# Projection weights: paired hi/lo weight tiles in one SBUF pool, with a DRAM cache of the split weights reloaded through the gpsimd DMA queue

A Trainium2 kernel in Tile, reviewed for correctness before it was run.

## The reference

~~~python
import math
import jax, jax.numpy as jnp
from jax import lax
import numpy as np
D_MODEL = 1024
BATCH = 1
SEQ = 2048
DEPTH = 1
DEC_BATCH = 8
DEC_SEQ = 4
PAST_LEN = 16384
PAGE_SIZE = 128
A_HEAD_DIM = 64
A_HEADS = D_MODEL // A_HEAD_DIM
A_WIDTH = A_HEADS * A_HEAD_DIM
A_DECAY_LORA = 64
A_ICL_LORA = 64
A_GN_EPS = 64e-5
B_HEADS = 4
B_QK_DIM = D_MODEL // 8
B_V_DIM = 2 * B_QK_DIM
B_QK_WIDTH = B_HEADS * B_QK_DIM
B_V_WIDTH = B_HEADS * B_V_DIM
RET_CHUNK = 128
ROPE_BASE = 10000.0
LN_EPS = 1e-5
SHIFT_WIDTH = 3 * A_WIDTH + A_DECAY_LORA + A_ICL_LORA
IN_SPLITS = (A_WIDTH, A_WIDTH, A_WIDTH, A_DECAY_LORA, A_ICL_LORA,
             A_WIDTH,
             B_QK_WIDTH, B_QK_WIDTH, B_V_WIDTH, B_V_WIDTH,
             D_MODEL, D_MODEL)
IN_WIDTH = sum(IN_SPLITS)
DEEPNORM_ALPHA = (2.0 * DEPTH) ** 0.25
DEEPNORM_BETA = (8.0 * DEPTH) ** -0.25
kernel_name = 'rwkv7_retention_gated_hybrid_step'
def _split(p, sizes):
    out, o = [], 0
    for s in sizes:
        out.append(p[..., o:o + s])
        o += s
    return out
def _norm(x, eps):
    xf = x.astype(jnp.float32)
    m = jnp.mean(xf, axis=-1, keepdims=True)
    v = jnp.mean(jnp.square(xf - m), axis=-1, keepdims=True)
    return ((xf - m) * lax.rsqrt(v + eps)).astype(x.dtype)
def _rotary(x, pos):
    half = x.shape[-1] // 2
    theta = 1.0 / (ROPE_BASE ** jnp.linspace(0.0, 1.0, half, dtype=jnp.float32))
    ang = pos[:, None] * theta[None, :]
    cos = jnp.cos(ang)[None, :, None, :].astype(x.dtype)
    sin = jnp.sin(ang)[None, :, None, :].astype(x.dtype)
    x1, x2 = x[..., :half], x[..., half:]
    return jnp.concatenate([x1 * cos - x2 * sin, x1 * sin + x2 * cos], axis=-1)
def _rwkv7_recurrence(s0, r, w, k, v, kk, a):
    def step(s, inp):
        r_t, w_t, k_t, v_t, kk_t, a_t = inp
        s_kk = jnp.einsum('nhvk,nhk->nhv', s, kk_t)
        s = (s * w_t[:, :, None, :] - s_kk[..., None] * (kk_t * a_t)[:, :, None, :]
             + v_t[..., None] * k_t[:, :, None, :])
        return s, jnp.einsum('nhvk,nhk->nhv', s, r_t)
    xs = tuple(jnp.swapaxes(t, 0, 1) for t in (r, w, k, v, kk, a))
    s, y = lax.scan(step, s0, xs)
    return s, jnp.swapaxes(y, 0, 1)
def _retention_chunk(s, q, k, v, log_gamma):
    L = q.shape[2]
    idx = jnp.arange(L, dtype=jnp.float32)
    diff = idx[:, None] - idx[None, :]
    decay = jnp.exp(jnp.maximum(diff, 0.0)[None] * log_gamma[:, None, None]) * (diff >= 0)[None]
    scores = jnp.einsum('nhid,nhjd->nhij', q, k) * decay[None]
    inner = jnp.einsum('nhij,nhje->nhie', scores, v)
    cross = jnp.einsum('nhid,nhde->nhie', q, s) * jnp.exp((idx[None, :] + 1.0) * log_gamma[:, None])[None, :, :, None]
    k_dec = k * jnp.exp((L - 1.0 - idx)[None, :] * log_gamma[:, None])[None, :, :, None]
    s_new = s * jnp.exp(L * log_gamma)[None, :, None, None] + jnp.einsum('nhjd,nhje->nhde', k_dec, v)
    return s_new, inner + cross
def _retention(s0, q, k, v):
    n, t = q.shape[0], q.shape[1]
    log_gamma = jnp.log1p(-jnp.exp2(-5.0 - jnp.arange(B_HEADS, dtype=jnp.float32)))
    L = RET_CHUNK if t % RET_CHUNK == 0 else t
    nc = t // L
    def blocks(z):
        return z.reshape(n, nc, L, B_HEADS, z.shape[-1]).transpose(1, 0, 3, 2, 4)
    def body(s, qkv):
        return _retention_chunk(s, qkv[0], qkv[1], qkv[2], log_gamma)
    s, o = lax.scan(body, s0, (blocks(q), blocks(k), blocks(v)))
    return s, o.transpose(1, 0, 3, 2, 4).reshape(n, t, B_HEADS, B_V_DIM)
def _layer(x, c, shift_prev, s_wkv, s_ret, pos0,
           w_ada, b_ada, w_in, mu_shift, w0, w_decay_up, a0, w_icl_up, k_k, k_a, r_k,
           gn_a_gain, gn_a_bias, w_out, ln_gain, ln_bias):
    n, t, _ = x.shape
    dt = x.dtype
    ada = jax.nn.silu(c) @ w_ada + b_ada
    shift_c, scale_c, gate_c = _split(ada, (D_MODEL, D_MODEL, D_MODEL))
    u = x * (1.0 + scale_c[:, None, :]) + shift_c[:, None, :]
    proj = u @ w_in
    p_sh = proj[..., :SHIFT_WIDTH]
    prev = jnp.concatenate([shift_prev[:, None, :].astype(dt), p_sh[:, :-1]], axis=1)
    p_mix = p_sh + (prev - p_sh) * mu_shift
    new_shift = p_sh[:, -1]
    r, k, v, wd, ad = _split(p_mix, IN_SPLITS[:5])
    z_a, q_b, k_b, v_b, z_b, g_a, g_b = _split(proj[..., SHIFT_WIDTH:], IN_SPLITS[5:])
    w_log = -jax.nn.softplus(-(w0 + jnp.tanh(wd) @ w_decay_up)) - 0.5
    decay = jnp.exp(-jnp.exp(w_log.astype(jnp.float32)))
    a = jax.nn.sigmoid(a0 + ad @ w_icl_up)
    hs = (n, t, A_HEADS, A_HEAD_DIM)
    kk = (k * k_k).reshape(hs).astype(jnp.float32)
    kk = kk / jnp.maximum(jnp.sqrt(jnp.sum(kk * kk, axis=-1, keepdims=True)), 1e-12)
    k_mod = k * (1.0 + (a - 1.0) * k_a)
    f32 = lambda z: z.reshape(hs).astype(jnp.float32)
    r_h, k_h, v_h, a_h = f32(r), f32(k_mod), f32(v), f32(a)
    s_wkv_new, y_a = _rwkv7_recurrence(s_wkv.astype(jnp.float32), r_h, decay.reshape(hs), k_h, v_h, kk, a_h)
    y_a = _norm(y_a, A_GN_EPS).reshape(n, t, A_WIDTH).astype(dt) * gn_a_gain + gn_a_bias
    bonus = (jnp.sum(r_h * k_h * r_k.astype(jnp.float32), axis=-1, keepdims=True) * v_h).reshape(n, t, A_WIDTH)
    o_a = (y_a + bonus.astype(dt)) * jax.nn.silu(z_a)
    pos = jnp.arange(t, dtype=jnp.float32) + pos0
    q_h = _rotary(q_b.reshape(n, t, B_HEADS, B_QK_DIM), pos).astype(jnp.float32)
    k_hb = _rotary(k_b.reshape(n, t, B_HEADS, B_QK_DIM), pos).astype(jnp.float32) * (B_QK_DIM ** -0.5)
    v_hb = v_b.reshape(n, t, B_HEADS, B_V_DIM).astype(jnp.float32)
    s_ret_new, y_b = _retention(s_ret.astype(jnp.float32), q_h, k_hb, v_hb)
    o_b = _norm(y_b, LN_EPS).reshape(n, t, B_V_WIDTH).astype(dt) * jax.nn.silu(z_b)
    merged = jax.nn.sigmoid(g_a) * o_a + jax.nn.sigmoid(g_b) * o_b
    sub = merged @ w_out
    y = _norm(DEEPNORM_ALPHA * x + gate_c[:, None, :] * sub, LN_EPS) * ln_gain + ln_bias
    return y, new_shift, s_wkv_new, s_ret_new
def setup_inputs(seed: int = 0) -> dict:
    key = jax.random.key(seed)
    ks = jax.random.split(key, 24)
    def nrm(k, shape, s):
        return jax.random.normal(k, shape, jnp.float32) * s
    col_scale = np.ones((IN_WIDTH,), np.float32)
    col_scale[2 * A_WIDTH:3 * A_WIDTH] = DEEPNORM_BETA
    vb0 = SHIFT_WIDTH + A_WIDTH + 2 * B_QK_WIDTH
    col_scale[vb0:vb0 + B_V_WIDTH] = DEEPNORM_BETA
    w0_base = jnp.tile(jnp.linspace(-6.5, -1.5, A_HEAD_DIM, dtype=jnp.float32), A_HEADS)
    return {
        'x_prompt': nrm(ks[0], (BATCH, SEQ, D_MODEL), 1.0),
        'x_sample': nrm(ks[1], (DEC_BATCH, DEC_SEQ, D_MODEL), 1.0),
        'c_prompt': nrm(ks[2], (BATCH, D_MODEL), 1.0),
        'c_sample': nrm(ks[3], (DEC_BATCH, D_MODEL), 1.0),
        'state_shift': nrm(ks[4], (DEPTH, DEC_BATCH, SHIFT_WIDTH), 1.0),
        'state_wkv': nrm(ks[5], (DEPTH, DEC_BATCH, A_HEADS, A_HEAD_DIM, A_HEAD_DIM), 1.0),
        'state_ret': nrm(ks[6], (DEPTH, DEC_BATCH, B_HEADS, B_QK_DIM, B_V_DIM), 0.3),
        'w_ada': nrm(ks[7], (DEPTH, D_MODEL, 3 * D_MODEL), 0.5 * D_MODEL ** -0.5),
        'b_ada': nrm(ks[8], (DEPTH, 3 * D_MODEL), 0.01),
        'w_in': nrm(ks[9], (DEPTH, D_MODEL, IN_WIDTH), D_MODEL ** -0.5) * jnp.asarray(col_scale),
        'mu_shift': jax.random.uniform(ks[10], (DEPTH, SHIFT_WIDTH), jnp.float32),
        'w0': w0_base[None, :] + nrm(ks[11], (DEPTH, A_WIDTH), 0.1),
        'w_decay_up': nrm(ks[12], (DEPTH, A_DECAY_LORA, A_WIDTH), 0.5 * A_DECAY_LORA ** -0.5),
        'a0': nrm(ks[13], (DEPTH, A_WIDTH), 0.1),
        'w_icl_up': nrm(ks[14], (DEPTH, A_ICL_LORA, A_WIDTH), A_ICL_LORA ** -0.5),
        'k_k': 0.85 + nrm(ks[15], (DEPTH, A_WIDTH), 0.02),
        'k_a': 1.0 + nrm(ks[16], (DEPTH, A_WIDTH), 0.02),
        'r_k': nrm(ks[17], (DEPTH, A_HEADS, A_HEAD_DIM), 0.1),
        'gn_a_gain': 1.0 + nrm(ks[18], (DEPTH, A_WIDTH), 0.02),
        'gn_a_bias': nrm(ks[19], (DEPTH, A_WIDTH), 0.01),
        'w_out': nrm(ks[20], (DEPTH, D_MODEL, D_MODEL), DEEPNORM_BETA * D_MODEL ** -0.5),
        'ln_gain': 1.0 + nrm(ks[21], (DEPTH, D_MODEL), 0.02),
        'ln_bias': nrm(ks[22], (DEPTH, D_MODEL), 0.01),
    }
def reference(x_prompt, x_sample, c_prompt, c_sample, state_shift, state_wkv, state_ret,
              w_ada, b_ada, w_in, mu_shift, w0, w_decay_up, a0, w_icl_up, k_k, k_a, r_k,
              gn_a_gain, gn_a_bias, w_out, ln_gain, ln_bias):
    h_p, h_s = x_prompt, x_sample
    sh_p, wkv_p, ret_p, sh_s, wkv_s, ret_s = [], [], [], [], [], []
    dt_p = x_prompt.dtype
    for l in range(DEPTH):
        params = (w_ada[l], b_ada[l], w_in[l], mu_shift[l], w0[l], w_decay_up[l], a0[l], w_icl_up[l],
                  k_k[l], k_a[l], r_k[l], gn_a_gain[l], gn_a_bias[l], w_out[l], ln_gain[l], ln_bias[l])
        zero_shift = jnp.zeros((BATCH, SHIFT_WIDTH), dt_p)
        zero_wkv = jnp.zeros((BATCH, A_HEADS, A_HEAD_DIM, A_HEAD_DIM), jnp.float32)
        zero_ret = jnp.zeros((BATCH, B_HEADS, B_QK_DIM, B_V_DIM), jnp.float32)
        h_p, s1, s2, s3 = _layer(h_p, c_prompt, zero_shift, zero_wkv, zero_ret, 0, *params)
        h_s, t1, t2, t3 = _layer(h_s, c_sample, state_shift[l], state_wkv[l], state_ret[l], PAST_LEN, *params)
        sh_p.append(s1.astype(dt_p))
        wkv_p.append(s2.astype(dt_p))
        ret_p.append(s3.astype(dt_p))
        sh_s.append(t1.astype(state_shift.dtype))
        wkv_s.append(t2.astype(state_wkv.dtype))
        ret_s.append(t3.astype(state_ret.dtype))
    return (h_p, h_s, jnp.stack(sh_p), jnp.stack(wkv_p), jnp.stack(ret_p),
            jnp.stack(sh_s), jnp.stack(wkv_s), jnp.stack(ret_s))
_drawn_inputs = setup_inputs
def setup_inputs(seed=0):
    import zlib
    import numpy as np
    out = dict(_drawn_inputs(seed))
    spreads = {}
    factors = {'r_k': 16.858,
     'gn_a_gain': 168.984,
     'gn_a_bias': 200.0,
     'ln_gain': 7.498,
     'ln_bias': 42.397}
    for name, (base, spread) in spreads.items():
        noise = np.random.default_rng([zlib.crc32(name.encode()), seed]).standard_normal(out[name].shape)
        drawn = base * np.exp(spread * noise) if base else spread * noise
        out[name] = __import__('jax').numpy.asarray(drawn.astype(out[name].dtype))
    for name, factor in factors.items():
        out[name] = (out[name] * factor).astype(out[name].dtype)
    return out
~~~

## The kernel before

This version passed the check below.

Parts that the change does not touch are left out, as marked.

~~~python
import heapq
import math
from contextlib import ExitStack
import numpy as np
import concourse.bass as bass
import concourse.tile as tile
from concourse import mybir
F32 = mybir.dt.float32
F32R = mybir.dt.float32r
F16 = mybir.dt.float16
I32 = mybir.dt.int32
AF = mybir.ActivationFunctionType
ALU = mybir.AluOpType
AX = mybir.AxisListType
PSUM = bass.MemoryType.PSUM
DRAM = bass.MemoryType.DRAM
MUL, ADD, SUB, MAX = ALU.mult, ALU.add, ALU.subtract, ALU.max
D = 1024
NK = D // 128
SEG = 512
JT = 256
C = JT // 64
HD = 64
NPAIR = 8
NH_B = 4
NDEC = 8
TDEC = 4
ND = NDEC * TDEC
PAST = 16384
SHW = 3200
NSB = SHW // 128
ALPHA = 2.0 ** 0.25
LN_EPS = 1e-5
GN_EPS = 64e-5
CDEC = math.exp(-0.5)
LN2 = math.log(2.0)
NWR, NWH, NWL, NFX, ND3, NT3, NT2, NT5 = 4, 4, 4, 4, 7, 2, 6, 11
GRP = 1000
STAY = 1.5
WIN = 1000
AHEAD = 1000000
NOB = 1
ORDER = "G0 A D P0 R G1 S O M0 P1 M1"
LAST = "P0 P1 R G0 G1 S O M0 M1"
DL = 2.55
FIRST = 24, 41, 57, 0, 8
HU = 0
WARM = 0
AH = (((0,0),(1,0)),((2,0),),((3,0),),((4,0),),((0,1),(1,1)),((2,1),),((3,1),),((4,1),))
RUN = 2
RWIN = 3000
UPO = 700
JBN = 3, 2, 2, 2, 2
JB=dict(zip(("AR", "W", "UV", "BT", "Z"), JBN))
NPP,NSM = 3,3
VOFF = {}
# ... lines 57 to 60 left out
NVEC = _o
COFF = {}
# ... lines 63 to 68 left out
NCST = _o
def _gammas():
    return np.log1p(-np.exp2(-5.0 - np.arange(NH_B, dtype=np.float32))).astype(np.float64)
def host_constants(seq):
# ... lines 73 to 81 left out
    put("ma", np.tile(np.concatenate([strict, incl], 1), (2, 1)))
# ... lines 83 to 88 left out
    levels = np.tile(np.concatenate(lev, 1), (2, 1)).astype(f)
# ... lines 90 to 94 left out
    put("scan", np.tile(sm.reshape(1, -1), (128, 1)))
# ... lines 96 to 106 left out
    put("md", np.tile(md, (4, 1)))
# ... lines 108 to 113 left out
    put("sq", np.tile(oh, (4, 1)))
    put("sq32", np.tile(oh.T.reshape(1, -1), (128, 1)))
# ... lines 116 to 128 left out
def host_layout(x_prompt, x_sample, c_prompt, c_sample, state_shift, state_wkv, state_ret, w_ada, b_ada, w_in,
                mu_shift, w0, w_decay_up, a0, w_icl_up, k_k, k_a, r_k, gn_a_gain, gn_a_bias, w_out, ln_gain, ln_bias):
    ac = np.ascontiguousarray
    A = np.asarray
# ... lines 133 to 188 left out
_PSTRIDE = 1 << 24
MARG = 0
_LAT = {"PE": {None: 0.20, "PE": 0.0}, "ACT": {None: 0.16, "PE": 0.25 + MARG, "ACT": 0.13}, "DVE": {None: 0.14, "PE": 0.25 + MARG},
        "POOL": {None: 0.08, "PE": 0.20 + MARG}}
_ZERO = np.zeros(1, np.int8)
class View:
# ... lines 195 to 199 left out
    def _new(self, v, op, dt=None):
        return View(self.t, v, self.ops + (op,), dt or self.dt)
    def __getitem__(self, ix):
        if isinstance(ix, tuple) and len(ix) > 1 and isinstance(ix[0], int):
            raise IndexError("partition index")
# ... lines 205 to 209 left out
    def broadcast_to(self, shape):
        return self._new(np.broadcast_to(self.v, shape), lambda a: a.broadcast_to(shape))
    def rearrange(self, pat, **kw):
        left, right = (self._terms(x) for x in pat.split("->"))
        size = dict(kw)
# ... lines 215 to 256 left out
class VTile:
    def __init__(self, tag, shape, dt, name, whole):
# ... lines 259 to 266 left out
        self.nops = 0
        self.first = self.last = None
        self.placed = False
        self.free_at = 0.0
        self.reads, self.writes = [], []
        self.view = View(self, v, (), dt)
class Tag:
    def __init__(self, pool, tag, bufs, psum):
        self.pool, self.tag, self.bufs, self.psum = pool, tag, bufs, psum
        self.order, self.next = [], 0
        self.free = [0.0] * bufs
        self.waiting = []
        self.live = set()
    def prepare(self):
        ends, self.conc = [], []
        for i, t in enumerate(self.order):
            t.idx = i
            while ends and ends[0] < t.first.num:
                heapq.heappop(ends)
            heapq.heappush(ends, t.last.num)
            self.conc.append(len(ends))
        self.need = max(self.conc)
        assert self.need <= self.bufs, (self.pool.name, self.tag, self.need)
        self.conc = np.array(self.conc)
    def fits(self, t):
        if not self.free:
            return False
        if t.idx == self.next:
            return True
        ahead = sorted([i for i in self.live if i > self.next] + [t.idx])
        j, n = self.next, len(ahead)
        for i in ahead:
            if i > j:
                if n + int(self.conc[j:i].max()) > self.bufs:
                    return False
                j = i
            n -= 1
            if i >= t.idx:
                break
        return True
    def place(self, t):
        self.live.add(t.idx)
        t.placed = True
        while self.next < len(self.order) and self.order[self.next].placed:
            self.next += 1
        return self.free.pop(0)
    def release(self, t):
        self.live.discard(t.idx)
        self.free.append(t.free_at)
        self.free.sort()
class VPool:
# ... lines 318 to 320 left out
    def tile(self, shape, dt, tag=None, name=None, bufs=None):
        key = tag or name
        if key not in self.tags:
            self.tags[key] = Tag(self, key, bufs or self.bufs, self.space is PSUM)
        t = VTile(self.tags[key], list(shape), dt, name or key, self.space is PSUM)
        return t.view
class Op:
    __slots__ = ("eng", "after", "fn", "succ", "npred", "ready", "new", "tiles", "prio", "sig", "num", "occ", "lat", "start", "name", "lab")
_OUTS = ("out", "out_")
_INS = ("in_", "in0", "in1", "lhsT", "rhs", "bias", "scale", "scalar", "scalar1", "scalar2", "identity", "data0", "data1")
class Eng:
    def __init__(self, plan, name):
        self.plan, self.name = plan, name
    def __getattr__(self, method):
        def call(*a, **kw):
            return self.plan.add(self.name, method, a, kw)
        return call
class Plan:
    def __init__(self, tc, ctx):
        self.tc, self.nc, self.ctx = tc, tc.nc, ctx
        self.ops, self.pools = [], []
        self.tensor, self.vector, self.scalar, self.gpsimd, self.sync = (Eng(self, n) for n in
                                                                        ("PE", "DVE", "ACT", "POOL", "SP"))
        self.prio_off = 0
        self.hold = self.queue = None
    def pool(self, name, bufs, space=None):
        p = VPool(self, name, bufs, space)
        self.pools.append(p)
        return p
    def add(self, eng, method, a, kw):
        outs, ins = [], []
        for k, x in list(enumerate(a)) + list(kw.items()):
# ... lines 353 to 376 left out
        for x in outs:
            b = x.box()
            t = x.t
            t.writes = [e for e in t.writes if not _covers(b, e[1])]
            t.reads = [e for e in t.reads if not _covers(b, e[1])]
            t.writes.append((op, b))
        for x in ins:
            x.t.reads.append((op, x.box()))
        for t in {id(x.t): x.t for x in outs + ins}.values():
            t.nops += 1
            t.last = op
            op.tiles.append(t)
            if t.first is None:
                t.first = op
                op.new.append(t)
                t.tag.order.append(t)
            elif id(t.first) not in preds:
                t.first.after.append(op)
                op.npred += 1
        if self.hold is not None:
            preds[id(self.hold)] = self.hold
        if eng == "SP" and self.queue is not None:
            if self.queue:
                self.queue[-1].after.append(op)
                op.npred += 1
            self.queue.append(op)
        for q in preds.values():
            if q is not op:
                q.succ.append(op)
                op.npred += 1
        real = getattr(getattr(self.nc, {"PE": "tensor", "DVE": "vector", "ACT": "scalar", "POOL": "gpsimd",
                                         "SP": "sync"}[eng]), method)
        res = lambda x: x.real() if isinstance(x, View) else x
        op.fn = lambda: real(*[res(x) for x in a], **{k: res(x) for k, x in kw.items()})
        self.ops.append(op)
        return op
    def cost(self, eng, method, a, kw, outs, ins):
        if method == "dma_start":
            x = (outs + ins)[0]
            mb = x.v.shape[0] * x.elems() * 4 / 1e6
            return ("dma", mb / 0.36), 0.47, {None: DL}
        out = outs[0]
        n = out.elems()
        lat = _LAT[eng]
        if eng == "PE":
            r = kw["lhsT"] if "lhsT" in kw else kw["in_"]
            K, M = r.v.shape[0], int(np.prod(r.v.shape[1:]))
            if "lhsT" not in kw:
                return ("mm", "transpose", 128, 128, r.v.shape[0]), 0.105, lat
            return ("mm", r.dt.name, K, M, n), _pe_cost(r.dt, K, M, n), lat
        ps = any(x.t.whole for x in outs + ins)
        src = [x for x in ins if x.elems() > 1]
        n = max([n] + [x.elems() for x in src])
        col = sum(x.elems() == 1 for x in ins) if n > 1 else 0
        name = method
        if eng == "ACT":
            f = a[2] if method == "activation" else None
            table = 1 if f is AF.Ln else 0 if f in (AF.Tanh, AF.Exp) else None
            return (eng, name, ps, n, col, table), (0.052 if ps else 0.094) + n / 1200.0 + 0.094 * col, lat
        if eng == "DVE":
            rate = 0.96
            if method in ("tensor_copy", "tensor_scalar") and not ps:
                rate = 3.84 if all(x.dt is F16 for x in outs + ins) else 1.92
            if method == "tensor_tensor" and not ps and all(x.dt is F16 for x in outs + ins):
                rate = 1.92
            return (eng, name, ps, n, col, out.dt.name, src[0].dt.name if src else ""), 0.067 + n / rate / 1000.0 + 0.061 * col, lat
        if kw.get("op") is ALU.pow:
            occ = 0.298 + 0.165 * n
            name = "pow"
# ... lines 446 to 449 left out
        else:
            occ = 0.11 + n / 960.0 + 0.083 * col
        return (eng, name, False, n, col), occ, lat
    def schedule(self):
        engines = ("PE", "DVE", "ACT", "POOL", "SP")
        t_eng = {e: 0.0 for e in engines}
        soon = {e: [] for e in engines}
# ... lines 457 to 461 left out
        def offer(op):
# ... lines 463 to 466 left out
            for t in op.new:
                if not t.tag.fits(t):
                    t.tag.waiting.append(op)
                    return
# ... lines 471 to 478 left out
        while n < total:
            best = None
            for e in engines:
# ... lines 482 to 488 left out
                if best is None or st < best[0]:
                    best = (st, e)
            if best is None:
                raise RuntimeError("no operation can go on: too few buffers")
            st, e = best
# ... lines 494 to 498 left out
            if e == "PE" and shown < 0.1 and st > small + RUN:
                c = [(x[0], i) for i, x in enumerate(av) if not (x[2].sig[3] <= 64 or x[2].sig[1] == "float16")]
                if c and min(c)[0] - av[0][0] < RWIN:
                    k = min(c)[1]
            elif e == "PE" and shown < 0.1 and GRP:
                c = [(x[0], i) for i, x in enumerate(av) if x[2].sig[3] <= 64 or x[2].sig[1] == "float16"]
                if c and min(c)[0] - av[0][0] < GRP:
                    k = min(c)[1]
            elif e == "PE" and STAY and st < since + STAY and (av[0][2].sig[3] <= 64 or av[0][2].sig[1] == "float16"):
                c = [(x[0], i) for i, x in enumerate(av) if not (x[2].sig[3] <= 64 or x[2].sig[1] == "float16")]
                if c and min(c)[0] - av[0][0] < WIN:
                    k = min(c)[1]
            if k:
                op = av.pop(k)[2]
                heapq.heapify(av)
            else:
                op = heapq.heappop(av)[2]
            if not all(t.tag.fits(t) for t in op.new):
                offer(op)
                continue
# ... lines 519 to 526 left out
            occ = op.occ
            if e == "ACT" and op.sig[-1] is not None and op.sig[0] == "ACT":
                if table is not None and table != op.sig[-1]:
                    occ += 1.3
                table = op.sig[-1]
            if e == "PE":
                load = (0.027 if op.sig[1] == "float16" else 0.107) * op.sig[3] / 128
                st += max(0.0, load - shown) if op.sig[3] > 64 or shown > 0.02 else 0.0
                if shown < 0.1:
                    since = st
                else:
                    small = st
                shown = 0.02 if op.sig[3] <= 64 else 0.027 if op.sig[1] == "float16" else 1.0
            op.start = st
            t_eng[e] = st + occ
            end = st + occ
            if e == "SP":
                dma = end = max(dma, end) + op.sig[1]
            done = end + op.lat[None]
            order.append(op)
            n += 1
            started.add(op.num)
            while front in started:
                started.discard(front)
                front += 1
            while far and far[0][0] <= front + AHEAD:
# ... lines 553 to 561 left out
            for g in woken:
                if g.free and g.waiting:
                    w, g.waiting = sorted(g.waiting, key=lambda o: o.prio), []
                    for o in w:
                        offer(o)
# ... lines 567 to 571 left out
            for q in op.succ:
                q.npred -= 1
                q.ready = max(q.ready, end + op.lat.get(q.eng, op.lat[None]))
                if q.npred == 0:
                    offer(q)
        self.span = max(t_eng.values())
        return order
    def emit(self):
        order = self.schedule()
        real = {}
        for p in self.pools:
            kw = {} if p.space is None else {"space": p.space}
            real[id(p)] = self.ctx.enter_context(self.tc.tile_pool(name=p.name, bufs=p.bufs, **kw))
        with self.tc.manual_schedule():
            for op in order:
                for t in op.new:
                    g = t.tag
                    t.real = real[id(g.pool)].tile(t.shape, t.dt, tag=g.tag, name=t.name, bufs=g.bufs)
# ... lines 590 to 596 left out
def _pe_cost(dt, K, M, n):
    if dt is F32R:
        return max(0.107, 0.003 + n / 2400.0)
    if dt is F16:
        return max(0.027, n / 2400.0)
    if M <= 64 and n <= 64:
# ... lines 603 to 606 left out
class Mixer:
    def __init__(self, ctx, tc, i, o, seq, dseg):
        self.tc, self.i, self.o = tc, i, o
        pl = self.pl = Plan(tc, ctx)
        nc = self.nc = pl
        self.T, self.V, self.A, self.G = nc.tensor, nc.vector, nc.scalar, nc.gpsimd
        self.ns = seq // SEG
        self.dseg = dseg
        pool = pl.pool
        self.cp = pool("cp", 1)
        self.up = pool("up", 1)
        self.wr = pool("wr", NWR)
        self.wh = pool("wh", NWH)
        self.wl = pool("wl", NWL)
        self.t5p = pool("t5", NT5)
        self.fxp = pool("fx", NFX)
        self.t3p = pool("t3", NT3)
        self.t2p = pool("t2", NT2)
        self.jb = pool("jb", 2)
        self.j1 = pool("j1", 1)
        self.tn = pool("tn", 4)
        self.d3p = pool("d3", ND3)
        self.drp = pool("drp", 1, space=DRAM)
        self.pp = pool("pp", NPP, space=PSUM)
        self.sm = pool("sm", NSM, space=PSUM)
        self.ch = pool("ch", 1, space=PSUM)
        self.yy = pool("yy", 1, space=PSUM)
        self.mg = {}
        self.begin = None
        self.first, self.early, self.turn = {}, {}, []
        self.zf = []
        self.zd = {}
        self.lwop = None
        self.setup()
    def t5(self, shape=(128, 512), dt=F32):
        return self.t5p.tile(list(shape), dt, tag="t5", name="t5")
    def fx(self, shape=(128, 512), dt=F32):
        return self.fxp.tile(list(shape), dt, tag="fx", name="fx")
    def t3(self, shape=(128, JT), dt=F32):
        return self.t3p.tile(list(shape), dt, tag="t3", name="t3")
    def d3(self, shape=(128, JT), dt=F32):
        return self.d3p.tile(list(shape), dt, tag="d3", name="d3")
    def t2(self, shape=(128, JT), dt=F32):
        return self.t2p.tile(list(shape), dt, tag="t2", name="t2")
    def ps(self, shape=(128, 512)):
        return self.sm.tile(list(shape), F32, tag="sm", name="sm")
    def tiny(self, n=16, dt=F32):
        return self.tn.tile([128, n], dt, tag="tn%d%s" % (n, "i" if dt == I32 else ""), name="tn", bufs={72: 1, 48: 2, 8: 2}.get(n, 4))
    def act(self, out, in_, func, bias=0.0, scale=1.0):
        return self.A.activation(out, in_, func, bias=bias, scale=scale)
    def setup(self):
        cp, i, nc = self.cp, self.i, self.nc
        c1 = lambda shape, name, dt=F32: cp.tile(list(shape), dt, name=name)
# ... lines 660 to 671 left out
        self.ada = cp.tile([128, 16, 9], F32, name="ada")
# ... lines 673 to 675 left out
        z = self.j1.tile([128, 4, D], F32, tag="zt", name="wa")
# ... lines 677 to 683 left out
    def setup2(self):
        self.vdram = self.drp.tile([ND, D], F32, name="vdram")
        self.gdram = self.drp.tile([9, D], F32, name="gdram")
        cp, i, nc = self.cp, self.i, self.nc
        c1 = lambda shape, name, dt=F32: cp.tile(list(shape), dt, name=name)
# ... lines 689 to 724 left out
        self.ddram = self.drp.tile([128, 65, ND], F32, name="ddram")
# ... lines 726 to 752 left out
    def ada_gate(self):
        nc = self.nc
        for c in range(2):
# ... lines 756 to 771 left out
            nc.sync.dma_start(out=self.gdram[:, s], in_=g[0:9])
    def hilo(self, hi, lo, src, eng=None):
        self.A.copy(out=hi, in_=src)
        (eng or self.V).tensor_tensor(out=lo, in0=src, in1=hi.bitcast(F32), op=SUB)
    def uprep(self, s):
# ... lines 777 to 788 left out
        for k in range(NK):
            if s == 0:
                self.ada_block(k)
            new = self.t5 if s == 0 else self.fx
            x = new()
            nc.sync.dma_start(out=x, in_=self.i["xt"][s, k])
# ... lines 795 to 799 left out
            hi = self.up.tile([128, SEG + ND], F32R, tag="uh%d" % k, name="uh")
            lo = self.up.tile([128, SEG + ND], F32R, tag="ul%d" % k, name="ul")
            parts = [(u[:, 0:256], 0), (xd[:, k, :], 256), (u[:, 256:512], 256 + ND)] if dec else [(u, 0)]
            for src, c0 in parts:
                d = slice(c0, c0 + src.shape[1])
                self.V.tensor_copy(out=hi[:, d], in_=src)
                self.V.tensor_tensor(out=lo[:, d], in0=src, in1=hi[:, d].bitcast(F32), op=SUB)
            if s == 0 and k < HU:
                self.begin = self.pl.ops[-1]
            self.uh.append(hi)
            self.ul.append(lo)
        if s == 0:
            nc.sync.dma_start(out=self.cst, in_=self.i["cst"])
            self.pl.queue = None
            self.pl.hold = self.lwop = self.turn[-1]
        self.rope = [self.cp.tile([128, 512], F32, tag="rope%d" % j, name="rope") for j in range(2)]
        for j in range(2):
            nc.sync.dma_start(out=self.rope[j], in_=self.i["rope"][s, j])
    def ahead(self, n, g):
        new = lambda tag: self.jb.tile([128, 512], F32R, tag=tag, name="w0", bufs=JB[tag])
        blk = FIRST[n]
        kw = {}
        if n == 2:
            t = self.jb.tile([128, 2, 512], F32R, tag="W", name="w0", bufs=JB["W"])
            kw = dict(hi=t[:, 0], lo=t[:, 1])
        elif n == 3:
            kw = dict(hi=new("AR"), lo=new("BT"))
        elif n == 4:
            kw = dict(hi=new("UV"), lo=self.fx(dt=F32R))
        self.first[blk, g] = self.wload(self.i["wf"][blk, g], **kw)
        if g == 0 and n > 2:
            self.early[blk] = (self.ch, self.yy)[n - 3].tile([128, 512], F32, tag=("ch", "yy")[n - 3], name="pp")
    def wload(self, ap, hi=None, lo=None, gate=None):
        raw = self.wr.tile([128, 512], F32, tag="wr", name="wr")
        self.nc.sync.dma_start(out=raw, in_=ap)
        if gate is not None:
            g = self.t2()
            self.nc.sync.dma_start(out=g, in_=self.gdram[0:1, gate * 256:(gate + 1) * 256].broadcast_to([128, 256]))
            r = raw.rearrange("p (k c) -> p k c", k=2)
            self.G.tensor_tensor(out=r, in0=r, in1=g.unsqueeze(1).broadcast_to([128, 2, 256]), op=MUL)
        hi = self.wh.tile([128, 512], F32R, tag="wh", name="wh") if hi is None else hi
        self.A.copy(out=hi, in_=raw)
        lo = self.wl.tile([128, 512], F32R, tag="wl", name="wl") if lo is None else lo
        self.G.tensor_tensor(out=lo, in0=raw, in1=hi.bitcast(F32), op=SUB)
        return hi, lo
    def proj(self, s, blk, dst):
        dec = s == self.dseg
        n = 2 if dec else 1
        pts = [self.early.pop(blk, None) or self.pp.tile([128, 512], F32, tag="pp", name="pp") for _ in range(n)]
        for g in range(2):
            hi, lo = self.first.pop((blk, g), None) or self.wload(self.i["wf"][blk, g])
            for k4 in range(4):
                k = g * 4 + k4
                ks = slice(k4 * 128, (k4 + 1) * 128)
                for q, (w, u) in enumerate(((hi, self.uh), (hi, self.ul), (lo, self.uh))):
                    for j in range(n):
                        mv = u[k][:, j * 272:(j + 1) * 272] if dec else u[k][:, 0:512]
                        self.pl.hold = self.begin if s == 0 and k == 0 and blk in FIRST else None
                        self.T.matmul(pts[j][:, 0:272] if dec else pts[j], lhsT=w[:, ks], rhs=mv,
                                      start=(k == 0 and q == 0), stop=(k == 7 and q == 2))
# ... lines 860 to 867 left out
    def proj_mix(self, s, b, y=None):
# ... lines 869 to 873 left out
        self.G.tensor_copy(out=self.carry[:, b:b + 1], in_=t[:, 512:513])
        y = self.t5() if y is None else y
        for p, c0, n in parts:
            self.V.scalar_tensor_tensor(out=y[:, c0:c0 + n], in0=p, scalar=self.omu[:, b:b + 1], in1=t[:, c0:c0 + n],
                                        op0=MUL, op1=ADD)
        if s == self.ns - 1:
            p, c0, n = parts[-1]
            self.V.tensor_copy(out=self.lastp[:, b:b + 1], in_=p[:, n - 1:n])
        return y
    def lora_seg(self, s):
# ... lines 884 to 886 left out
        for w in range(2):
            L = self.j1.tile([128, 512], F32R, tag="lora%d" % w, name="lora")
# ... lines 889 to 892 left out
    def lora_weights(self, p):
        self.pl.hold = self.lwop
        raw = self.t2((128, 2, 128))
        self.nc.sync.dma_start(out=raw, in_=self.i["wl"][p, :, 0:2])
        self.pl.hold = None
        w = self.jb.tile([128, 3, 128], F32R, tag="lw", name="lw")
        self.A.copy(out=w[:, 0:2], in_=raw)
        for q in range(2):
            r = slice(q * 64, q * 64 + 64)
# ... lines 902 to 918 left out
    def rstd(self, var, eps, n, P=128):
        V = self.V
# ... lines 921 to 927 left out
        return y
    def headsum(self, ps, x, hi, lo):
        self.hilo(hi, lo, x, self.G)
        self.T.matmul(ps, lhsT=self.bones, rhs=hi, start=True, stop=False)
        self.T.matmul(ps, lhsT=self.bones, rhs=lo, start=False, stop=True)
    def pair_inputs(self, s, p):
# ... lines 934 to 945 left out
        g = self.jb.tile([128, 512], F32, tag="gate", name="gate_t")
# ... lines 947 to 951 left out
    def job(self, s, p, j, r, k, v, kn, g, lw):
        V, A, G, T = self.V, self.A, self.G, self.T
# ... lines 954 to 972 left out
        P = self.t2((128, C, 65))
        self.act(P, cu, AF.Exp, scale=-0.5 * CDEC)
        PL = self.jb.tile([128, C], F32, tag="PL", name="PL")
# ... lines 976 to 978 left out
        AR = self.jb.tile([128, C, 128], F32, tag="AR", name="AR", bufs=JB["AR"])
        BK = self.j1.tile([128, C, 128], F32, tag="BK", name="BK")
# ... lines 981 to 987 left out
        for h in range(2):
            R = slice(h * 64, h * 64 + 64)
# ... lines 990 to 997 left out
        bv = self.jb.tile([128, JT], F32, tag="bv", name="bv")
        V.tensor_tensor(out=bv, in0=ps[:, 0:JT], in1=v2, op=MUL)
        UV = self.jb.tile([128, C, 2, 64], F32, tag="UV", name="UV", bufs=JB["UV"])
# ... lines 1001 to 1010 left out
        BT = self.jb.tile([128, C, 128], F32, tag="BT", name="BT", bufs=JB["BT"])
        A.copy(out=BT, in_=ps)
        W = self.jb.tile([128, 2, C, 128], F32, tag="W", name="W", bufs=JB["W"])
        ma = self.cc("ma").unsqueeze(1).broadcast_to([128, C, 128])
        B16 = self.j1.tile([128, C, 64], F16, tag="B16", name="B16")
        HS = (slice(0, 64), slice(64, 128))
        Bl, MB = self.diag("L"), self.diag("M")
        for h in range(2):
            R = HS[h]
# ... lines 1020 to 1027 left out
        M16 = self.j1.tile([128, C, 64], F16, tag="M16", name="M16")
        V.tensor_tensor(out=M16, in0=B16, in1=i16, op=ADD)
        zx = lambda: self.jb.tile([128, 2, C, 64], F16, tag="ZX", name="ZX")
        hh = lambda: self.jb.tile([128, C, 64], F16, tag="HH", name="HH")
# ... lines 1032 to 1040 left out
        ZX = zx()
        V.tensor_tensor(out=ZX[:, 0], in0=M16, in1=lv(0), op=MUL)
        ZB = blocks("Z", ZX[:, 0])
# ... lines 1044 to 1048 left out
        for l in range(1, 6):
            ps = self.ps()
            prod(c3(ps[:, 0:JT]), MB, ZX[:, 1])
            H = hh()
# ... lines 1053 to 1056 left out
            ZX = zx()
            self.A.copy(out=ZX, in_=ps)
            if l < 5:
                ZB = blocks("Z", ZX[:, 0])
# ... lines 1061 to 1065 left out
        H = hh()
# ... lines 1067 to 1069 left out
        Z = self.jb.tile([128, C, 64], F32, tag="Z", name="Z", bufs=JB["Z"])
        V.tensor_tensor(out=Z, in0=c3(ps[:, 0:JT]), in1=ZX[:, 0], op=ADD)
        Y = self.yy.tile([128, 512], F32, tag="yy", name="yy")
# ... lines 1073 to 1075 left out
        for c in range(C):
            cp = self.ch.tile([128, 512], F32, tag="ch", name="ch")
            X, U, S = (cp[:, q * 64:(q + 1) * 64] for q in range(3))
# ... lines 1079 to 1083 left out
            for h in range(2):
                R = HS[h]
# ... lines 1086 to 1094 left out
            if c < C - 1:
                for h in range(2):
                    R = HS[h]
# ... lines 1098 to 1104 left out
        ps = self.yy.tile([128, 512], F32, tag="yy", name="po")[:, 0:JT].rearrange("p (q t) -> p q t", q=2)
# ... lines 1106 to 1121 left out
    def decode(self):
        V, A, G, T, nc = self.V, self.A, self.G, self.T, self.nc
        HS = (slice(0, 64), slice(64, 128))
# ... lines 1125 to 1180 left out
        AR = self.jb.tile([128, 8, 64], F32, tag="AR", name="AR", bufs=JB["AR"])
        BK = self.j1.tile([128, 8, 64], F32, tag="BK", name="BK")
# ... lines 1183 to 1197 left out
        bv = self.jb.tile([128, 8, ND], F32, tag="bv", name="bv")
# ... lines 1199 to 1203 left out
        W = self.jb.tile([128, 2, 8, 64], F32, tag="W", name="W", bufs=JB["W"])
# ... lines 1205 to 1208 left out
        BT = self.jb.tile([128, 8, 64], F32, tag="BT", name="BT", bufs=JB["BT"])
# ... lines 1210 to 1212 left out
        UV = self.jb.tile([128, 8, 64], F32, tag="UV", name="UV", bufs=JB["UV"])
# ... lines 1214 to 1222 left out
        big = lambda: self.pp.tile([128, 512], F32, tag="pp", name="pp")
# ... lines 1224 to 1258 left out
        for p in range(NPAIR):
# ... lines 1260 to 1270 left out
            nc.sync.dma_start(out=self.o["nws"][p], in_=st)
        def gate(z, g, x):
            t = d8()
            self.act(t, z, AF.Tanh, scale=0.5)
# ... lines 1275 to 1346 left out
    def mtile(self, b):
        if self.mg.get(b) is None:
            self.mg[b] = (self.up.tile([128, 512], F32R, tag="mh%d" % b, name="mh"),
                          self.up.tile([128, 512], F32R, tag="ml%d" % b, name="ml"))
        return self.mg[b]
    def groupnorm(self, Y3, n):
        V = self.V
# ... lines 1354 to 1363 left out
    def rotary(self, parts, out):
        V = self.V
# ... lines 1366 to 1373 left out
    def ret_proj(self, s, h):
        V, A, G, T = self.V, self.A, self.G, self.T
        dec = s == self.dseg
        q = self.t5()
        self.rotary(self.proj(s, 33 + h, 33 + h), q)
        k = self.t5()
        parts = self.proj(s, 37 + h, 37 + h)
        self.rotary(parts, k)
        vt = self.j1.tile([128, 4, 256], F32, tag="vt", name="vt")
        pv = [self.pp.tile([128, 2, 256], F32, tag="pp", name="pp") for _ in range(2)]
        pdv = self.ps() if dec else None
        for gi in range(4):
            hi, lo = self.wload(self.i["wv"][h, gi])
            for k2 in range(2):
                kt = gi * 2 + k2
                ws = slice(k2 * 256, (k2 + 1) * 256)
                for qi, (w, u) in enumerate(((hi, self.uh), (hi, self.ul), (lo, self.uh))):
                    for i in range(4):
                        c0 = i * 128 + (ND if dec and i > 1 else 0)
                        st = u[kt][:, c0:c0 + 128]
                        T.matmul(pv[i // 2][:, i % 2], lhsT=st, rhs=w[:, ws], start=kt == qi == i % 2 == 0, stop=(kt == 7 and qi == 2 and i % 2 == 1))
                    if dec:
                        T.matmul(pdv[0:ND, 0:256], lhsT=u[kt][:, 256:256 + ND], rhs=w[:, ws], start=(kt == 0 and qi == 0),
                                 stop=(kt == 7 and qi == 2))
        for i in range(2):
# ... lines 1399 to 1404 left out
    def ret_gate(self, s, h, e):
        g = self.jb.tile([128, 512], F32, tag="ob%d" % e, name="ob", bufs=NOB)
        self.silu_gate(s, 41 + 2 * h + e, 57 + 2 * h + e, 41 + 2 * h + e, 57 + 2 * h + e, g)
        self.ob[e] = g
    def ret_math(self, s, h):
        V, A, G, T = self.V, self.A, self.G, self.T
# ... lines 1411 to 1426 left out
        for half in range(2):
            yt = self.t5((128, 2, 256))
            py = self.ps().rearrange("p (c t) -> p c t", t=256)
            for c2 in range(2):
                c = half * 2 + c2
                T.matmul(py[:, c2], lhsT=sct[:, c], rhs=vt[:, c], start=True, stop=False)
                T.matmul(py[:, c2], lhsT=q4[:, c], rhs=self.sret[:, h], start=False, stop=True)
                pst = self.ps()
                T.matmul(pst[:, 0:256], lhsT=kd[:, c], rhs=vt[:, c], start=True, stop=True)
# ... lines 1436 to 1453 left out
    def outproj(self, s, h, dec):
        T, V, A, G = self.T, self.V, self.A, self.G
        last = s == self.ns - 1
        if last and h == NH_B - 1:
            return self.outproj_last(s)
        if h == 0:
            self.zt = self.j1.tile([128, 4, D], F32, tag="zt", name="zt")
        for q in range(4):
            qs = slice(q * 256, (q + 1) * 256)
            hi, lo = self.wload(self.i["wo"][h, q], gate=q if last else None)
            ws = [slice(k * 256, (k + 1) * 256) for k in range(2)]
            for i2 in range(2):
                pz = self.pp.tile([128, 2, 256], F32, tag="pp", name="pp")
                for j in range(2):
                    i = i2 * 2 + j
                    n = 0
                    for k in range(2):
                        mh, ml = self.mg[k]
                        for w, m in ((hi, mh), (hi, ml), (lo, mh)):
                            T.matmul(pz[:, j], lhsT=m[:, i * 128:(i + 1) * 128], rhs=w[:, ws[k]], start=n == 0, stop=n == 5)
                            n += 1
                z = self.zt[:, 2 * i2:2 * i2 + 2, qs]
                if h == 0 and last:
                    x = self.fx((128, 2, 256))
                    r = s * SEG + i2 * 256
                    self.nc.sync.dma_start(out=x, in_=self.i["xp"][r:r + 256, qs].rearrange("(j p) c -> p j c", j=2))
# ... lines 1480 to 1484 left out
            if dec:
                self.outproj_dec(h, [(q, (hi, lo))])
        self.mg = {}
        if h == NH_B - 1:
            rows = [slice(s * SEG + i * 128, s * SEG + (i + 1) * 128) for i in range(4)]
            self.final([[self.zt[:, i, 0:512], self.zt[:, i, 512:1024]] for i in range(4)], 128,
                       [self.i["xp"][r] for r in rows], [self.o["yp"][r] for r in rows], False)
    def outproj_last(self, s):
        T, V, A, G, nc = self.T, self.V, self.A, self.G, self.nc
        h = NH_B - 1
        ws = [slice(k * 256, (k + 1) * 256) for k in range(2)]
        rows = [slice(s * SEG + i * 128, s * SEG + (i + 1) * 128) for i in range(4)]
        hs = [slice(f * 512, (f + 1) * 512) for f in range(2)]
        gain, bias = ([self.up.tile([128, SEG + ND], F32, tag="u%s%d" % (c, 4 + r), name="row")[:, 0:512] for c in "hl"]
                      for r in range(2))
        for f in range(2):
            for t, src in ((gain[f], self.i["lng"][:, hs[f]]), (bias[f], self.i["lnb"][:, hs[f]])):
                nc.sync.dma_start(out=t, in_=src.broadcast_to([128, 512]))
        w = []
        for q in range(4):
            t = [self.up.tile([128, SEG + ND], F32R, tag="u%s%d" % (c, q), name="wo")[:, 0:512] for c in "hl"]
            w.append(self.wload(self.i["wo"][h, q], *t, gate=q))
        for i in range(4):
            if i % 2 == 0:
                st, mv = self.tiny(48), self.tiny(8)
            for f in range(2):
                pz = self.pp.tile([128, 2, 256], F32, tag="pp", name="pp")
                for j in range(2):
                    hi, lo = w[2 * f + j]
                    n = 0
                    for k in range(2):
                        mh, ml = self.mg[k]
                        for a, m in ((hi, mh), (hi, ml), (lo, mh)):
                            T.matmul(pz[:, j], lhsT=m[:, i * 128:(i + 1) * 128], rhs=a[:, ws[k]], start=n == 0, stop=n == 5)
                            n += 1
                z = self.zt[:, i, hs[f]]
# ... lines 1521 to 1530 left out
            for x in range(2):
                for f in range(2):
                    z = self.zt[:, i - 1 + x, hs[f]]
                    if f == 0 or i == 3:
                        V.scalar_tensor_tensor(out=z, in0=z, scalar=mv[:, 2 * x:2 * x + 1], in1=gain[f], op0=SUB, op1=MUL)
                        V.scalar_tensor_tensor(out=z, in0=z, scalar=rs[:, x:x + 1], in1=bias[f], op0=MUL, op1=ADD)
# ... lines 1537 to 1541 left out
    def outproj_dec(self, h, w):
        T, V, A = self.T, self.V, self.A
        ws = [slice(k * 256, (k + 1) * 256) for k in range(2)]
        for q, (hi, lo) in w:
            if h == 0:
                self.zd[q] = self.d3()
            if h == NH_B - 1 and q % 2 == 0:
                self.zf.append(self.fx())
            pd = self.ps()[0:ND, 0:256]
            n = 0
            for k in range(2):
                for a, m in ((hi, 0), (hi, 1), (lo, 0)):
                    T.matmul(pd, lhsT=self.md[m][:, 2 * h + k, :], rhs=a[:, ws[k]], start=n == 0, stop=n == 5)
                    n += 1
            z = self.zd[q][0:ND]
# ... lines 1557 to 1654 left out
def kernel(**inputs):
# ... lines 1656 to 1660 left out
    ins = {n: nc.dram_tensor("in_" + n, a.shape, mybir.dt.from_np(a.dtype), kind="ExternalInput").ap()
           for n, a in lay.items()}
    outs = {n: nc.dram_tensor("out_" + n, sh, F32, kind="ExternalOutput").ap() for n, sh in out_shapes(seq)}
# ... lines 1664 to 1668 left out
~~~

## The change

The three weight pools (raw, hi and lo) become one pool `ww` of three tiles. Each tile holds the float32r hi and lo parts of two 512-column weight groups. The first time a weight pair is needed it is split on ScalarE and GpSimd, and the result is stored to a DRAM tile. Later segments fetch the already split pair with one gpsimd DMA, which removes the repeated copy and subtract work. Raw weights now stage through the `fx` pool, and two of the blocks prepared ahead of segment 0 (24 and 41) use the same pair layout.

~~~diff
--- before.py
+++ after.py
@@ -33,9 +33,9 @@
 LN_EPS = 1e-5
 GN_EPS = 64e-5
 CDEC = math.exp(-0.5)
 LN2 = math.log(2.0)
-NWR, NWH, NWL, NFX, ND3, NT3, NT2, NT5 = 4, 4, 4, 4, 7, 2, 6, 11
+NWB, NFX, ND3, NT3, NT2, NT5 = 3, 4, 7, 2, 6, 11
 GRP = 1000
 STAY = 1.5
 WIN = 1000
 AHEAD = 1000000
@@ -292,8 +292,10 @@
         if not self.free:
             return False
         if t.idx == self.next:
             return True
+        if self.tag == "ww":
+            return False
         ahead = sorted([i for i in self.live if i > self.next] + [t.idx])
         j, n = self.next, len(ahead)
         for i in ahead:
             if i > j:
@@ -413,9 +415,9 @@
     def cost(self, eng, method, a, kw, outs, ins):
         if method == "dma_start":
             x = (outs + ins)[0]
             mb = x.v.shape[0] * x.elems() * 4 / 1e6
-            return ("dma", mb / 0.36), 0.47, {None: DL}
+            return ("dma", mb / 0.36), 1.0 if eng == "POOL" else 0.47, {None: DL}
         out = outs[0]
         n = out.elems()
         lat = _LAT[eng]
         if eng == "PE":
@@ -539,9 +541,9 @@
                 shown = 0.02 if op.sig[3] <= 64 else 0.027 if op.sig[1] == "float16" else 1.0
             op.start = st
             t_eng[e] = st + occ
             end = st + occ
-            if e == "SP":
+            if op.sig[0] == "dma":
                 dma = end = max(dma, end) + op.sig[1]
             done = end + op.lat[None]
             order.append(op)
             n += 1
@@ -614,11 +616,9 @@
         self.dseg = dseg
         pool = pl.pool
         self.cp = pool("cp", 1)
         self.up = pool("up", 1)
-        self.wr = pool("wr", NWR)
-        self.wh = pool("wh", NWH)
-        self.wl = pool("wl", NWL)
+        self.ww = pool("ww", NWB)
         self.t5p = pool("t5", NT5)
         self.fxp = pool("fx", NFX)
         self.t3p = pool("t3", NT3)
         self.t2p = pool("t2", NT2)
@@ -626,8 +626,9 @@
         self.j1 = pool("j1", 1)
         self.tn = pool("tn", 4)
         self.d3p = pool("d3", ND3)
         self.drp = pool("drp", 1, space=DRAM)
+        self.cache = {}
         self.pp = pool("pp", NPP, space=PSUM)
         self.sm = pool("sm", NSM, space=PSUM)
         self.ch = pool("ch", 1, space=PSUM)
         self.yy = pool("yy", 1, space=PSUM)
@@ -825,30 +826,48 @@
         elif n == 3:
             kw = dict(hi=new("AR"), lo=new("BT"))
         elif n == 4:
             kw = dict(hi=new("UV"), lo=self.fx(dt=F32R))
-        self.first[blk, g] = self.wload(self.i["wf"][blk, g], **kw)
+        if not kw:
+            if g == 0:
+                self.wfirst = self.ww.tile([128, 2, 2, 512], F32R, tag="ww", name="ww")
+            kw = dict(hi=self.wfirst[:, g, 0], lo=self.wfirst[:, g, 1])
+        self.first[blk, g] = self.split(self.i["wf"][blk, g], **kw)
         if g == 0 and n > 2:
             self.early[blk] = (self.ch, self.yy)[n - 3].tile([128, 512], F32, tag=("ch", "yy")[n - 3], name="pp")
-    def wload(self, ap, hi=None, lo=None, gate=None):
-        raw = self.wr.tile([128, 512], F32, tag="wr", name="wr")
-        self.nc.sync.dma_start(out=raw, in_=ap)
+    def split(self, src, hi, lo, gate=None):
+        raw = self.fx()
+        self.nc.sync.dma_start(out=raw, in_=src)
         if gate is not None:
             g = self.t2()
             self.nc.sync.dma_start(out=g, in_=self.gdram[0:1, gate * 256:(gate + 1) * 256].broadcast_to([128, 256]))
             r = raw.rearrange("p (k c) -> p k c", k=2)
             self.G.tensor_tensor(out=r, in0=r, in1=g.unsqueeze(1).broadcast_to([128, 2, 256]), op=MUL)
-        hi = self.wh.tile([128, 512], F32R, tag="wh", name="wh") if hi is None else hi
         self.A.copy(out=hi, in_=raw)
-        lo = self.wl.tile([128, 512], F32R, tag="wl", name="wl") if lo is None else lo
         self.G.tensor_tensor(out=lo, in0=raw, in1=hi.bitcast(F32), op=SUB)
         return hi, lo
+    def wpair(self, name, ix, srcs, keep=True):
+        key = (name,) + ix
+        w = self.ww.tile([128, 2, 2, 512], F32R, tag="ww", name="ww")
+        if key in self.cache:
+            self.G.dma_start(out=w, in_=self.cache[key])
+        else:
+            for g, src in enumerate(srcs):
+                self.split(src, w[:, g, 0], w[:, g, 1])
+            if keep:
+                self.cache[key] = self.drp.tile([128, 2, 2, 512], F32, name="wc_" + "_".join(map(str, key)))
+                self.nc.sync.dma_start(out=self.cache[key], in_=w.bitcast(F32))
+        return [(w[:, g, 0], w[:, g, 1]) for g in range(2)]
     def proj(self, s, blk, dst):
         dec = s == self.dseg
         n = 2 if dec else 1
         pts = [self.early.pop(blk, None) or self.pp.tile([128, 512], F32, tag="pp", name="pp") for _ in range(n)]
+        if (blk, 0) in self.first:
+            ws = [self.first.pop((blk, g)) for g in range(2)]
+        else:
+            ws = self.wpair("wf", (blk,), [self.i["wf"][blk, g] for g in range(2)], s < self.ns - 1)
         for g in range(2):
-            hi, lo = self.first.pop((blk, g), None) or self.wload(self.i["wf"][blk, g])
+            hi, lo = ws[g]
             for k4 in range(4):
                 k = g * 4 + k4
                 ks = slice(k4 * 128, (k4 + 1) * 128)
                 for q, (w, u) in enumerate(((hi, self.uh), (hi, self.ul), (lo, self.uh))):
@@ -1382,9 +1401,11 @@
         vt = self.j1.tile([128, 4, 256], F32, tag="vt", name="vt")
         pv = [self.pp.tile([128, 2, 256], F32, tag="pp", name="pp") for _ in range(2)]
         pdv = self.ps() if dec else None
         for gi in range(4):
-            hi, lo = self.wload(self.i["wv"][h, gi])
+            if gi % 2 == 0:
+                wp = self.wpair("wv", (h, gi), [self.i["wv"][h, gi + g] for g in range(2)], s < self.ns - 1)
+            hi, lo = wp[gi % 2]
             for k2 in range(2):
                 kt = gi * 2 + k2
                 ws = slice(k2 * 256, (k2 + 1) * 256)
                 for qi, (w, u) in enumerate(((hi, self.uh), (hi, self.ul), (lo, self.uh))):
@@ -1459,9 +1480,16 @@
         if h == 0:
             self.zt = self.j1.tile([128, 4, D], F32, tag="zt", name="zt")
         for q in range(4):
             qs = slice(q * 256, (q + 1) * 256)
-            hi, lo = self.wload(self.i["wo"][h, q], gate=q if last else None)
+            if last:
+                if q % 2 == 0:
+                    wg = self.ww.tile([128, 2, 2, 512], F32R, tag="ww", name="ww")
+                hi, lo = self.split(self.i["wo"][h, q], wg[:, q % 2, 0], wg[:, q % 2, 1], gate=q)
+            else:
+                if q % 2 == 0:
+                    wp = self.wpair("wo", (h, q), [self.i["wo"][h, q + g] for g in range(2)], s < self.ns - 2)
+                hi, lo = wp[q % 2]
             ws = [slice(k * 256, (k + 1) * 256) for k in range(2)]
             for i2 in range(2):
                 pz = self.pp.tile([128, 2, 256], F32, tag="pp", name="pp")
                 for j in range(2):
@@ -1502,9 +1530,9 @@
                 nc.sync.dma_start(out=t, in_=src.broadcast_to([128, 512]))
         w = []
         for q in range(4):
             t = [self.up.tile([128, SEG + ND], F32R, tag="u%s%d" % (c, q), name="wo")[:, 0:512] for c in "hl"]
-            w.append(self.wload(self.i["wo"][h, q], *t, gate=q))
+            w.append(self.split(self.i["wo"][h, q], *t, gate=q))
         for i in range(4):
             if i % 2 == 0:
                 st, mv = self.tiny(48), self.tiny(8)
             for f in range(2):
~~~

## The check

The check is the build for the chip, then a run in the instruction-level simulator with its race detector on. The run must end, and the outputs must be finite and agree with the reference within bounds. The ways it can end:

A. it passes
B. a data race: two accesses to the same memory (SBUF, PSUM or DRAM) that nothing orders, a PSUM bank conflict among them
C. a semaphore race: a wait that different increments can meet, or an increment or clear that is not ordered with a wait and can change what the wait sees
D. deadlock or hang: instructions wait on each other for ever, whether the build finds the cycle, the simulator stops, or the run times out
E. NaN or inf turns up in an output or on the way
F. wrong values: finite, but they differ from the reference by more than the check allows
G. a read of memory that was never written or still holds another tile's data, or an access out of bounds
H. the build refuses the kernel: no space, an operand or instruction that the hardware rules do not allow, or a check of the builder such as low-precision accumulation
I. the chip stops the program with an error

## The review, before the run

**Weights prepared ahead of segment 0 (least trusted).** In `ahead`, n = 2, 3 and 4 get their own tiles, while n = 0 and n = 1 both leave `kw` empty. Both therefore take the new path:

`if g == 0: self.wfirst = self.ww.tile(...)`
`kw = dict(hi=self.wfirst[:, g, 0], lo=self.wfirst[:, g, 1])`

There is a single attribute `wfirst` for two blocks. `AH` gives the order (0,0),(1,0), then (2,0),(3,0),(4,0), then (0,1),(1,1). Its eight entries match the eight trips of the `k` loop in `uprep`. Traced:

- (0,0): tile A is allocated, and block 24 group 0 goes to A[:,0].
- (1,0): tile B is allocated and `wfirst` becomes B. Block 41 group 0 goes to B[:,0].
- (0,1): block 24 group 1 goes to B[:,1], because `wfirst` is no longer A.
- (1,1): block 41 group 1 goes to B[:,1] as well.

So `self.first[24,1]` and `self.first[41,1]` are the same views, and A[:,1] is never used. Every `ahead` call comes before the first `proj`, which needs the whole of `self.uh`. When `proj(0, 24, …)` is recorded, the last writer of B[:,1] is the block 41 split. `Plan.add` drops covered writes, so the matmuls depend on that later split.

The overwrite is correctly ordered: the (1,1) copy waits for the earlier subtract, and the matmuls wait for the (1,1) split. Neither the race detector nor the unwritten-memory check has anything to report.

The old code allocated separate `wh` and `wl` tiles for each call, so this hazard is new.

**Size of the error.** Block 24 is the last of the 25 shift blocks (3072 to 3199) and holds `wd` and `ad`. For all 512 tokens of segment 0, input rows 512 to 1023 meet the columns of block 41. Half the variance of `wd` and `ad` is replaced by unrelated numbers. `ad @ w_icl_up` has about unit scale, so `a` moves by tenths, and the decay moves too. `y_a` is normalised and multiplied by a gain near 169, so the prompt output of the first 512 tokens is far off but finite. The final WKV state may hide it through decay; `yp` will not.

**Checked and found safe.**
- SBUF space: three `ww` tiles of 8 KiB equal the old 3 × 4 × 2 KiB.
- `ww` slots: A and B are live together, plus at most one pair, which is 3. In-order placement with `conc <= bufs` leaves the earliest unfinished op able to proceed.
- `fx` slots: in `ahead(4,1)` two `lo` tiles and one raw are live, 3 of 4. Elsewhere a raw tile lives only inside `split`.
- Cache contents: `keep` is `s < self.ns - 1` for `wf` and `wv`, and `s < self.ns - 2` for `wo`. Gated weights of the last segment bypass the cache. Keys are unique, and blocks taken from `first` are cached at segment 1.
- Cache order: the store on sync and the load on gpsimd meet on a tracked DRAM tile, so a completion wait orders them.
- Dtypes: the store reads `w.bitcast(F32)`, which needs no cast. The load goes from float32 to float32r, a cast that the Trainium skill's DMA page allows only on gpsimd. The values were already rounded, so it changes nothing.
- PSUM use and the start/stop flags are unchanged.
- Model edits (`op.sig[0] == "dma"`, the POOL cost) affect only the planned order.

**Remaining doubt.** A call to `wload` left in an unseen part would stop the build, as would an unseen `fx` user that lifts the need above 4.

A 4%, B 2%, C 1%, D 4%, E 1%, F 79%, G 2%, H 7%, I 0%.

Forecast: F.

## The result

The version gave wrong values.

~~~text
output 0 (1, 2048, 1024): relative error 1.915e-01 (under 2e-2 is asked for); farthest at (0, 421, 673): 10.193652153015137 for -20.71368980407715
output 1 (8, 4, 1024): relative error 1.954e-06 (under 2e-2 is asked for); farthest at (7, 1, 602): -23.256027221679688 for -23.255857467651367
output 2 (1, 1, 3200): relative error 4.932e-07 (under 2e-2 is asked for); farthest at (0, 0, 859): 2.373670816421509 for 2.373668670654297
output 3 (1, 1, 16, 64, 64): relative error 6.334e-05 (under 2e-2 is asked for); farthest at (0, 0, 11, 46, 5): -5.221534729003906 for -5.215556621551514
output 4 (1, 1, 4, 128, 256): relative error 7.156e-07 (under 2e-2 is asked for); farthest at (0, 0, 3, 126, 6): -8.137300491333008 for -8.137307167053223
output 5 (1, 8, 3200): relative error 4.641e-07 (under 2e-2 is asked for); farthest at (0, 7, 163): 3.196457862854004 for 3.1964609622955322
output 6 (1, 8, 16, 64, 64): relative error 2.278e-06 (under 2e-2 is asked for); farthest at (0, 1, 13, 58, 21): 1.533080816268921 for 1.5330252647399902
output 7 (1, 8, 4, 128, 256): relative error 2.673e-07 (under 2e-2 is asked for); farthest at (0, 0, 1, 63, 9): 0.7630014419555664 for 0.7630022168159485
~~~

## The repair

A later version passed the same check. Against the failing version:

~~~diff
--- before.py
+++ after.py
@@ -622,18 +622,19 @@
         self.fxp = pool("fx", NFX)
         self.t3p = pool("t3", NT3)
         self.t2p = pool("t2", NT2)
         self.jb = pool("jb", 2)
         self.j1 = pool("j1", 1)
         self.tn = pool("tn", 4)
         self.d3p = pool("d3", ND3)
         self.drp = pool("drp", 1, space=DRAM)
         self.cache = {}
+        self.wfirst = {}
         self.pp = pool("pp", NPP, space=PSUM)
         self.sm = pool("sm", NSM, space=PSUM)
         self.ch = pool("ch", 1, space=PSUM)
         self.yy = pool("yy", 1, space=PSUM)
         self.mg = {}
         self.begin = None
         self.first, self.early, self.turn = {}, {}, []
         self.zf = []
         self.zd = {}
@@ -823,20 +824,20 @@
         if n == 2:
             t = self.jb.tile([128, 2, 512], F32R, tag="W", name="w0", bufs=JB["W"])
             kw = dict(hi=t[:, 0], lo=t[:, 1])
         elif n == 3:
             kw = dict(hi=new("AR"), lo=new("BT"))
         elif n == 4:
             kw = dict(hi=new("UV"), lo=self.fx(dt=F32R))
         if not kw:
             if g == 0:
-                self.wfirst = self.ww.tile([128, 2, 2, 512], F32R, tag="ww", name="ww")
-            kw = dict(hi=self.wfirst[:, g, 0], lo=self.wfirst[:, g, 1])
+                self.wfirst[n] = self.ww.tile([128, 2, 2, 512], F32R, tag="ww", name="ww")
+            kw = dict(hi=self.wfirst[n][:, g, 0], lo=self.wfirst[n][:, g, 1])
         self.first[blk, g] = self.split(self.i["wf"][blk, g], **kw)
         if g == 0 and n > 2:
             self.early[blk] = (self.ch, self.yy)[n - 3].tile([128, 512], F32, tag=("ch", "yy")[n - 3], name="pp")
     def split(self, src, hi, lo, gate=None):
         raw = self.fx()
         self.nc.sync.dma_start(out=raw, in_=src)
         if gate is not None:
             g = self.t2()
             self.nc.sync.dma_start(out=g, in_=self.gdram[0:1, gate * 256:(gate + 1) * 256].broadcast_to([128, 256]))
~~~

## Which parts matter

Each of these was run through the same check:

- only the part of the repair at lines 631 to 631 (from `self.pp = pool("pp", NPP, space=PSUM)`) of the failing version: gave wrong values, as before

## Why

**The fault.** `ahead` prepares weight groups for the first projection blocks, `FIRST = 24, 41, 57, 0, 8`. For n = 2, 3 and 4 it fills `kw` with private tiles. For n = 0 (block 24) and n = 1 (block 41) `kw` stays empty, and both share one attribute:

`if g == 0:`
`self.wfirst = self.ww.tile([128, 2, 2, 512], F32R, tag="ww", name="ww")`
`kw = dict(hi=self.wfirst[:, g, 0], lo=self.wfirst[:, g, 1])`

That would work if both groups of a block were prepared before the next block began. `AH` interleaves them: its first entry is `((0,0),(1,0))` and its fifth is `((0,1),(1,1))`.

1. (0,0): tile A is made, and block 24 group 0 goes to A[:,0].
2. (1,0): tile B is made and the attribute now names B. Block 41 group 0 goes to B[:,0].
3. (0,1): block 24 group 1 goes to B[:,1].
4. (1,1): block 41 group 1 overwrites B[:,1].

`self.first[24, 1]` and `self.first[41, 1]` are thus views of the same bytes, and A[:,1] is never used. `proj` pops both groups of a block together, so block 24 cannot be projected from `self.first` before step 3. Step 4 stands in the same `AH` entry.

With `k = g * 4 + k4`, group 1 covers inner tiles 4 to 7, which are input rows 512 to 1023. In segment 0 those rows meet the columns of block 41 instead of block 24. Block 41 itself is right.

**How the message follows.** Block 24 holds columns 3072 to 3199, the decay and in-context-rate inputs of the RWKV branch. Entries of `self.first` are popped once. At segment 1 block 24 goes through `wpair` and is split afresh, so only the projection for the first 512 prompt tokens is wrong; later tokens can be reached through the shift row and the WKV state that segment 0 hands on.

Output 0 is wrong, with its farthest point at token 421. Output 3, the final WKV state, is at 6.334e-05 while the other passing outputs are at 2.3e-06 or below. That fits a segment-0 error mostly decayed by the end. Output 4 does not depend on block 24, and output 2 holds only the last token's row; both agree.

Nothing is unordered, and nothing unwritten is read. `Plan.add` replaces covered writes, so the matmuls wait for the last split into B[:,1]. The run therefore ends with finite, wrong numbers.

**The repair.** The two changed lines in `ahead` remove the fault. `self.wfirst[n] = ...` and `self.wfirst[n][:, g, 0]`, `self.wfirst[n][:, g, 1]` give each block its own tile again, so (0,1) fills A[:,1] and (1,1) fills B[:,1]. This is a cure: the bytes the matmuls read become the right ones. It needs no more `ww` slots, because A and B were both allocated already.

The third line, `self.wfirst = {}`, only creates the dictionary those lines index. Run alone it gave wrong values as before, because the failing `ahead` rebinds the attribute to a tile. The two `ahead` lines without it are not run; they index an attribute that nothing shown would have set.

The repair touches nothing else: the DRAM cache, the gpsimd reload, `split` with its `fx` staging, the slot rule in `fits` and the cost model all stay in the passing version.

**Not settled.** The call site of `ahead`, most of the body of `lora_seg` and the value given to `dseg` are left out above. The size of the error in `wd`, `ad` and the decay was not measured. That the decode outputs escape agrees with decode running in another segment, but nothing printed above fixes which one.

## On a chip

The fault would do the same harm on a chip: block 24 would be projected in segment 0 with half of block 41's weights, giving finite wrong prompt rows and no error. This rests on the code, since the wrong bytes are fixed by the order in which the kernel records its operations; no chip run is shown.

## The review in hindsight

The review named the cause and the right letter. The deciding step was to walk `AH` entry by entry against the single attribute `self.wfirst`. It noted that "block 24 group 1 goes to B[:,1], because `wfirst` is no longer A", and that (1,1) then writes the same views. It also saw that the overwrite is correctly ordered, which ruled out the race and unwritten-memory letters.

Its predictions fit the result. `yp` is off, with its farthest point at token 421, inside the first 512, and the final WKV state hides the error: output 3 shows 6.334e-05, far under the bound.

One argument rested on lines that are left out. It said "Every `ahead` call comes before the first `proj`", but the call site of `ahead` is not printed. The shown line `ws = [self.first.pop((blk, g)) for g in range(2)]` gives firmer ground: it forces (0,1) to precede block 24's projection, and (1,1) is in the same `AH` entry.

## What to carry to other kernels

When a change replaces a tile allocated per call with one held on an attribute across calls, list the real call order and check whether another owner rebinds the attribute in between. Interleaved preparation, such as group 0 of two blocks followed by group 1 of both, needs storage keyed by the block. Dependency tracking ordered this overwrite correctly, so here the only sign was a comparison with the reference. An error confined to one segment's rows points to what only that segment does.
